# A change to a kernel

A Trainium2 kernel in Tile. Each change is traced through the code before it is run; then its result is given, and at the end why.

## The inputs

From the reference program:

~~~python
D_MODEL = 2048
BATCH = 1
SEQ = 256
DEPTH = 1
CHUNK = 64
D_MIX = D_MODEL
D_CONV = D_MIX // 2
D_SSM = D_MIX - D_CONV
CONV_WIDTH = 31
SSM_GROUP = 16
SSM_GROUPS = D_SSM // SSM_GROUP
SSM_STATE = 64
N_MEM = 256
MEM_HEADS = 4
MEM_HEAD_DIM = D_MODEL // MEM_HEADS
PEER_HEADS = 8
PEER_KEYS = 128
PEER_EXPERTS = PEER_KEYS * PEER_KEYS
PEER_DKEY = 128
PEER_HALF = PEER_DKEY // 2
PEER_TOPK = 16
PEER_BLOCK = 128
EPS = 1e-6
kernel_name = "hybrid_conv_s5_peer_memxattn"
F32 = jnp.float32
~~~

The reference program's inputs, by name, type and shape:

~~~text
x: float32 [1, 256, 2048]
mem: float32 [1, 256, 2048]
norm_mix_g: float32 [1, 2048]
w_in: float32 [1, 2048, 3072]
conv_w: float32 [1, 31, 1024]
conv_b: float32 [1, 1024]
conv_ln_g: float32 [1, 1024]
conv_ln_b: float32 [1, 1024]
ssm_lam_re: float32 [1, 64, 64]
ssm_lam_im: float32 [1, 64, 64]
ssm_log_dt: float32 [1, 64]
ssm_b_re: float32 [1, 64, 64, 16]
ssm_b_im: float32 [1, 64, 64, 16]
ssm_c_re: float32 [1, 64, 16, 64]
ssm_c_im: float32 [1, 64, 16, 64]
ssm_d: float32 [1, 1024]
ssm_glu_w: float32 [1, 1024, 1024]
grp_norm_conv_g: float32 [1, 1024]
grp_norm_ssm_g: float32 [1, 1024]
w_out: float32 [1, 2048, 2048]
norm_mem_g: float32 [1, 2048]
mem_norm_g: float32 [1, 2048]
w_q_mem: float32 [1, 2048, 2048]
w_kv_mem: float32 [1, 2048, 4096]
w_o_mem: float32 [1, 2048, 2048]
norm_ffn_g: float32 [1, 2048]
peer_w_q: float32 [1, 2048, 1024]
peer_keys: float32 [1, 8, 2, 128, 64]
peer_u: float32 [1, 16384, 2048]
peer_v: float32 [1, 16384, 2048]
final_norm_g: float32 [2048]
~~~

## The kernel

This version passes the check below. Parts that the changes do not touch are left out, as marked.

~~~python
import math
from contextlib import ExitStack
import concourse.bass as bass
import concourse.tile as tile
from concourse import mybir
from concourse.masks import make_identity
from concourse._compat import with_exitstack
F32 = mybir.dt.float32
F32R = mybir.dt.float32r
BF16 = mybir.dt.bfloat16
I32 = mybir.dt.int32
U32 = mybir.dt.uint32
AF = mybir.ActivationFunctionType
ALU = mybir.AluOpType
AX = mybir.AxisListType
PSUM = bass.MemoryType.PSUM
DRAM = bass.MemoryType.DRAM
P = 128
T = 256
NTT = T // P
D = 2048
KT = D // P
CH = 1024
CQ = CH // P
CW = 31
PAD = CW - 1
KG = 2
AHEAD = 500
S5_AHEAD = 700
NPAIR = 32
NS = 64
NH = 4
HD = D // NH
PH = 8
TOPK = 16
NSLOT = PH * TOPK
NB = 128
EPS = 1e-6
MAGIC = 12582912.0
TWO_PI_HI = 6.28125
TWO_PI_LO = 2.0 * math.pi - 6.28125
NEG = -3.0e38
GATHER_BUFS = 5
KD = 6
DU = KD * P
DG = D - DU
GROUPS = ((1, 1, 2, 2, 2), (2, 2, 2, 2))
GC = 576
GU = 64
DC = D - GC
COLS = [slice(c, min(c + 512, DC)) for c in range(0, DC, 512)]
NCH = len(COLS)
VG_BUFS = 6
VR_BUFS = 4
LRB = 4
NWHOLE = 1
POOL_M = 0
W_IN, W_K, W_V = True, True, True
TAIL_AT = 110
ROUTE_RATE = 2.9
DENSE_RATE = 1.0
BUILD_RATE = 2.9
R_X = "APAV"
R_BY = ("PAAA", "PAVPAPVA")
@with_exitstack
def trunk(ctx, tc, a, out, dbg=None):
    nc = tc.nc
    V, S, G, PE, SY = nc.vector, nc.scalar, nc.gpsimd, nc.tensor, nc.sync
    def bc(ap, shape):
        return ap.to_broadcast(shape)
    consts = ctx.enter_context(tc.tile_pool(name="consts", bufs=1))
    small = ctx.enter_context(tc.tile_pool(name="small", bufs=4))
    dram = ctx.enter_context(tc.tile_pool(name="dram", bufs=1, space=DRAM))
    ident = consts.tile([P, P], F32, name="ident")
    make_identity(nc, ident)
    ones = consts.tile([P, P], F32, name="ones")
    V.memset(ones, 1.0 / CH)
    eps_t = consts.tile([P, 1], F32, name="eps_t")
    V.memset(eps_t, EPS)
    iota = consts.tile([P, T], F32, name="iota")
    G.iota(iota.bitcast(I32), pattern=[[1, T]], base=0, channel_multiplier=0)
    V.tensor_copy(iota, iota.bitcast(I32))
    identb = consts.tile([P, P], BF16, name="identb")
    V.tensor_copy(identb, ident)
    negp = consts.tile([P, 1], F32, name="negp")
    G.iota(negp.bitcast(I32), pattern=[[0, 1]], base=0, channel_multiplier=-1)
    V.tensor_copy(negp, negp.bitcast(I32))
    h_dram = dram.tile([T, D], F32, name="h_dram")
    def split(hi, lo, src):
        S.copy(hi, src)
        V.tensor_sub(lo, src, hi.bitcast(F32))
    def row_bcast(vec):
        return bass.AP(tensor=vec.tensor, offset=vec.offset, ap=[[0, P], [1, D]])
    def rstd_of(dst, ssq, n):
        S.activation(dst, ssq, AF.Sqrt, bias=eps_t[: dst.shape[0]], scale=1.0 / n)
        V.reciprocal(dst, dst)
    def row_rstd(ssq, name):
        r = consts.tile([P, NTT], F32, name=name)
        V.tensor_reduce(r, ssq, axis=AX.X, op=ALU.add)
        rstd_of(r, r, D)
        return r
    wbx = ctx.enter_context(ExitStack())
    uctx = ctx.enter_context(ExitStack())
    with ExitStack() as wctx:
        atx = wctx.enter_context(ExitStack())
        wp = wctx.enter_context(tc.tile_pool(name="wp", bufs=3, side="right"))
        at = atx.enter_context(tc.tile_pool(name="at", bufs=1))
        psm = wctx.enter_context(tc.tile_pool(name="psm", bufs=3, space=PSUM))
        pst = wctx.enter_context(tc.tile_pool(name="pst", bufs=2, space=PSUM))
        def act_tiles(pool=None):
            pool = pool or at
            hi = [pool.tile([P, 4, T], F32R, name=f"aT_hi{j}") for j in range(KT // 4)]
            lo = [pool.tile([P, 4, T], F32R, name=f"aT_lo{j}") for j in range(KT // 4)]
            return hi, lo
        def whole_matmuls(ps, x, raw, j, begin, end, rows_out):
            for i in range(KG):
                k = (j - (KT // KG - NWHOLE)) * KG + i
                first, last = begin and i == 0, end and i == KG - 1
                if rows_out:
                    for tt in range(NTT):
                        PE.matmul(ps[tt], x[:, k, tt * P:(tt + 1) * P], raw[:, i, :], start=first, stop=last)
                else:
                    for cb in range(4):
                        PE.matmul(ps[cb // 2][:, cb % 2, :], raw[:, i, cb * P:(cb + 1) * P], x[:, k, :],
                                  start=first and cb % 2 == 0, stop=last and cb % 2 == 1, skip_group_check=True)
        def linear(x, w, c0, ncol, evac, rows_out, kt=KT, korder=None, pool_lo=False, ahead=AHEAD, whole=None):
            xh, xl = x
            js = korder or range(kt // KG)
            for n, c in enumerate(range(c0, c0 + ncol, 512)):
                ps = [psm.tile([P, 512] if rows_out else [P, 2, T], F32, name="mm", tag="mm") for _ in range(2)]
                for m, j in enumerate(js):
                    with tc.high_priority(offset=ahead):
                        raw = wp.tile([P, KG, 512], F32, name="w_raw", bufs=5)
                        SY.dma_start(raw, w[j * KG * P:(j + 1) * KG * P, c:c + 512].rearrange("(k p) c -> p k c", p=P))
                        full = whole is not None and j >= kt // KG - NWHOLE
                        if full:
                            whole_matmuls(ps, whole, raw, j, m == 0, m == len(js) - 1, rows_out)
                            continue
                        hi = wp.tile([P, KG, 512], F32R, name="w_hi")
                        lo = wp.tile([P, KG, 512], F32R, name="w_lo")
                        S.copy(hi, raw)
                        if pool_lo and m % 2 == POOL_M:
                            G.tensor_sub(raw, raw, hi.bitcast(F32))
                            S.copy(lo, raw)
                        else:
                            V.tensor_sub(lo, raw, hi.bitcast(F32))
                    for i in range(KG):
                        k = j * KG + i
                        first, last = m == 0 and i == 0, m == len(js) - 1 and i == KG - 1
                        ah, al = xh[k // 4][:, k % 4, :], xl[k // 4][:, k % 4, :]
                        if rows_out:
                            for tt in range(NTT):
                                o = ps[tt]
                                ts = slice(tt * P, (tt + 1) * P)
                                PE.matmul(o, ah[:, ts], hi[:, i, :], start=first, stop=False)
                                PE.matmul(o, ah[:, ts], lo[:, i, :], start=False, stop=False)
                                PE.matmul(o, al[:, ts], hi[:, i, :], start=False, stop=last)
                        else:
                            for cb in range(4):
                                o = ps[cb // 2][:, cb % 2, :]
                                wh = hi[:, i, cb * P:(cb + 1) * P]
                                wl = lo[:, i, cb * P:(cb + 1) * P]
                                PE.matmul(o, wh, ah, start=first and cb % 2 == 0, stop=False, skip_group_check=True)
                                PE.matmul(o, wh, al, start=False, stop=False, skip_group_check=True)
                                PE.matmul(o, wl, ah, start=False, stop=last and cb % 2 == 1, skip_group_check=True)
                for half in range(2):
                    evac(n, half, ps[half])
                yield n
        def run(g):
            for _ in g:
                pass
        h1_dram = dram.tile([P, NTT, D], F32, name="h1_dram")
        k_dram = dram.tile([P, KT, T], F32, name="k_dram")
        v_dram = dram.tile([P, NTT, D], F32, name="v_dram")
        with ExitStack() as mctx:
            rows = mctx.enter_context(tc.tile_pool(name="rows", bufs=1))
            mp = mctx.enter_context(tc.tile_pool(name="mp", bufs=1))
            s5w = mctx.enter_context(tc.tile_pool(name="s5w", bufs=2))
            psb = mctx.enter_context(tc.tile_pool(name="psb", bufs=1, space=PSUM))
            def load_norm(src, gain, name):
                ssq = consts.tile([P, NTT, 4], F32, name=f"ssq_{name}")
                x = act_tiles()
                xw = mp.tile([P, NWHOLE * KG, T], F32, name="x_whole")
                for n in range(4):
                    cs_ = slice(512 * n, 512 * n + 512)
                    xc = rows.tile([P, NTT, 512], F32, name="xc", bufs=2)
                    SY.dma_start(xc, src[:, cs_].rearrange("(t p) d -> p t d", p=P))
                    gb = rows.tile([P, 512], F32, name="gb", bufs=2)
                    SY.dma_start(gb, row_bcast(gain)[:, cs_])
                    for tt in range(NTT):
                        junk = rows.tile([P, 512], F32, name="sqj")
                        S.activation(junk, xc[:, tt, :], AF.Square, accum_out=ssq[:, tt, n:n + 1])
                    V.tensor_mul(xc, xc, bc(gb[:, None, :], [P, NTT, 512]))
                    for tt in range(NTT):
                        pt = pst.tile([P, 4, P], F32, name="pt", tag="pt")
                        for i in range(4):
                            PE.transpose(pt[:, i, :], xc[:, tt, i * P:(i + 1) * P], ident)
                        ts = slice(tt * P, (tt + 1) * P)
                        split(x[0][n][:, :, ts], x[1][n][:, :, ts], pt)
                        k0 = max(KT - NWHOLE * KG - 4 * n, 0)
# ... lines 201 to 203 left out
                r8 = small.tile([P, NTT], F32, name="r8")
                V.tensor_scalar(r8, r, float(CH), None, op0=ALU.mult)
                dg = mp.tile([P, NTT, P], F32, name="dg", bufs=1)
                pr = pst.tile([P, T], F32, name="pr", tag="pt")
                for tt in range(NTT):
                    V.tensor_scalar(dg[:, tt, :], ident, r8[:, tt:tt + 1], None, op0=ALU.mult)
                    PE.matmul(pr[:, tt * P:(tt + 1) * P], ones, dg[:, tt, :], start=tt == 0, stop=tt == 1,
                              skip_group_check=True)
                rb = mp.tile([P, T], F32, name="rstd_bc")
                V.tensor_copy(rb, pr)
                return x, xw, r, rb
            def scaled(dst, ps, rb):
                S.copy(dst, ps)
                G.tensor_mul(dst, dst, bc(rb[:, None, :], [P, 2, T]))
            xT, xW, _, rbx = load_norm(a["x"], a["norm_mix_g"], "x")
            uT = mp.tile([P, CQ, T], F32, name="uT")
            run(linear(xT, a["w_in"], 2 * CH, CH, lambda n, half, ps: V.tensor_mul(
                uT[:, 4 * n + 2 * half:4 * n + 2 * half + 2, :], ps, bc(rbx[:, None, :], [P, 2, T])), False, ahead=0))
            lamr = rows.tile([NPAIR, P], F32, name="lamr", tag="gb", bufs=2)
            SY.dma_start(lamr, a["ssm_lam_re"].rearrange("(j w) p -> j (w p)", w=2))
            lami = rows.tile([NPAIR, P], F32, name="lami", tag="gb", bufs=2)
            SY.dma_start(lami, a["ssm_lam_im"].rearrange("(j w) p -> j (w p)", w=2))
            ldt = mp.tile([NPAIR, 2], F32, name="ldt")
            SY.dma_start(ldt, a["ssm_log_dt"].rearrange("(j w) -> j w", w=2))
            dtt = mp.tile([NPAIR, 2], F32, name="dtt")
            S.activation(dtt, ldt, AF.Exp)
            pack = mp.tile([NPAIR, 4, P], F32, name="pack")
            dtb = bc(dtt[:, :, None], [NPAIR, 2, NS])
            V.tensor_copy(pack[:, 0, :], lamr)
            V.tensor_copy(pack[:, 1, :], lami)
# ... lines 234 to 237 left out
            ptp = pst.tile([P, 4, P], F32, name="pt", tag="pt")
            for i in range(4):
                PE.transpose(ptp[:, i, :NPAIR], pack[:, i, :], ident[:NPAIR, :NPAIR])
            lam = mp.tile([P, 4, NPAIR], F32, name="lam")
            V.tensor_copy(lam, ptp[:, :, :NPAIR])
            lr, li, er, ei = (lam[:, i, :] for i in range(4))
            sc = mp.tile([P, 16, NPAIR], F32, name="sc")
            def s(i):
                return sc[:, i, :]
            rad = mp.tile([P, NPAIR], F32, name="rad")
# ... lines 248 to 254 left out
            fh = mp.tile([P, NPAIR], F32R, name="fh")
            S.copy(fh, s(2))
            fl = mp.tile([P, NPAIR], F32, name="fl")
            V.tensor_sub(fl, s(2), fh.bitcast(F32))
            S.activation(s(3), s(2), AF.Sin, scale=6.283185)
            S.activation(s(4), s(2), AF.Sin, scale=math.pi)
            V.tensor_mul(s(5), s(4), s(4))
            V.tensor_scalar(s(5), s(5), -2.0, 1.0, op0=ALU.mult, op1=ALU.add)
# ... lines 263 to 278 left out
            BT = [mp.tile([P, 2, CQ, P], F32R, name=f"BT{i}") for i in range(2)]
            CT = mp.tile([P, 2, CQ, P], F32, name="CT")
            for half in range(2):
                js = slice(half * 16, half * 16 + 16)
                braw = rows.tile([P, 2, 16, 16], F32, name="braw", tag="xc", bufs=2)
                for i, nm in enumerate(("ssm_b_re", "ssm_b_im")):
                    SY.dma_start(braw[:, i], a[nm].rearrange("(j w) p h -> (w p) j h", w=2)[:, js, :])
                bbd = rows.tile([P, 2, 16, 2, 16], F32, name="bbd", tag="xc", bufs=2)
                V.memset(bbd, 0.0)
                tb = rows.tile([P, 2, 16, 16], F32, name="tb", tag="sqj")
                for i, (u, v, op) in enumerate(((cr, ci, ALU.subtract), (ci, cr, ALU.add))):
                    V.tensor_mul(tb[:, 0], braw[:, 0], bc(u[:, js, None], [P, 16, 16]))
                    V.tensor_mul(tb[:, 1], braw[:, 1], bc(v[:, js, None], [P, 16, 16]))
                    for w in range(2):
                        ws = slice(w * NS, (w + 1) * NS)
                        V.tensor_tensor(bbd[ws, i, :, w, :], tb[ws, 0], tb[ws, 1], op=op)
                for i in range(2):
                    pt = pst.tile([P, 4, P], F32, name="pt", tag="pt")
# ... lines 297 to 300 left out
            par_i = mp.tile([P, 1], I32, name="par_i")
            G.iota(par_i, pattern=[[0, 1]], base=0, channel_multiplier=1)
            V.tensor_scalar(par_i, par_i, 4, 1, op0=ALU.logical_shift_right, op1=ALU.bitwise_and)
            par = mp.tile([P, 2], F32, name="par")
            V.tensor_copy(par[:, 1:2], par_i)
            V.tensor_scalar(par[:, 0:1], par[:, 1:2], -1.0, 1.0, op0=ALU.mult, op1=ALU.add)
            for i, nm in enumerate(("ssm_c_re", "ssm_c_im")):
                craw = rows.tile([P, CQ, NS], F32, name="craw", tag="xc", bufs=2)
                SY.dma_start(craw, a[nm].rearrange("(q g) h p -> (g h) q p", q=CQ))
                cbd = rows.tile([P, CQ, 2, NS], F32, name="cbd", tag="xc", bufs=2)
# ... lines 311 to 313 left out
                for hh in range(2):
                    pt = pst.tile([P, 4, P], F32, name="pt", tag="pt")
                    for q in range(4):
                        PE.transpose(pt[:, q, :], cbd[:, hh * 4 + q].rearrange("p w s -> p (w s)"), ident)
                    S.copy(CT[:, i, hh * 4:hh * 4 + 4, :], pt)
            vecs = mp.tile([6 * CQ, P], F32, name="vecs")
            for i, nm in enumerate(("conv_b", "conv_ln_g", "conv_ln_b", "grp_norm_conv_g", "grp_norm_ssm_g",
                                    "ssm_d")):
                SY.dma_start(vecs[i * CQ:(i + 1) * CQ, :], a[nm].rearrange("(q p) -> q p", p=P))
            cw = rows.tile([CW, CH], F32, name="cw", tag="xc", bufs=2)
            SY.dma_start(cw, a["conv_w"])
            pt = pst.tile([P, 4, P], F32, name="pt", tag="pt")
            PE.transpose(pt[:, 0, :6 * CQ], vecs, ident[:6 * CQ, :6 * CQ])
            colv = mp.tile([P, 6, CQ], F32, name="colv")
            V.tensor_copy(colv.rearrange("p a q -> p (a q)"), pt[:, 0, :6 * CQ])
            cwT = mp.tile([P, CQ, CW], F32, name="cwT")
            for hh in range(2):
                pt = pst.tile([P, 4, P], F32, name="pt", tag="pt")
                for q in range(4):
                    qq = hh * 4 + q
                    PE.transpose(pt[:, q, :CW], cw[:, qq * P:(qq + 1) * P], ident[:CW, :CW])
                V.tensor_copy(cwT[:, hh * 4:hh * 4 + 4, :], pt[:, :, :CW])
            iot_c = mp.tile([P, T], F32, name="iot_c")
            V.tensor_scalar(iot_c, iota, -float(P), None, op0=ALU.add)
            cpad = mp.tile([P, CQ, PAD + T], F32, name="cpad")
            V.memset(cpad[:, :, :PAD], 0.0)
            def ev_a(n):
                return lambda _, half, ps: scaled(cpad[:, 4 * n + 2 * half:4 * n + 2 * half + 2, PAD:], ps, rbx)
            def ev_g(n):
                def f(_, half, ps):
                    sg = s5w.tile([P, 2, T], F32, name="sg", tag="sg")
                    scaled(sg, ps, rbx)
                    S.activation(sg, sg, AF.Sigmoid)
                    o = cpad[:, 4 * n + 2 * half:4 * n + 2 * half + 2, PAD:]
                    V.tensor_mul(o, o, sg)
                return f
            def s5_tables(q):
                shp = [P, 4, T]
                v = sn = s5w.tile(shp, F32, name="sn")
                w = s5w.tile(shp, F32, name="ph_w", bufs=1)
                n = cs = s5w.tile(shp, F32, name="cs")
                for i in range(4):
                    S.activation(v[:, i, :], iot_c, AF.Copy, scale=fh.bitcast(F32)[:, 4 * q + i:4 * q + i + 1])
                    S.activation(w[:, i, :], iot_c, AF.Copy, scale=fl[:, 4 * q + i:4 * q + i + 1])
                G.tensor_add(n, v, w)
                G.tensor_scalar(n, n, 1.0, MAGIC, op0=ALU.mult, op1=ALU.add)
# ... lines 360 to 362 left out
                V.tensor_scalar(v, v, 0.5, -0.5, op0=ALU.min, op1=ALU.max)
                S.activation(cs, v, AF.Sin, scale=math.pi)
                S.activation(sn, v, AF.Sin, scale=6.283185)
                S.activation(cs, cs, AF.Square, scale=math.sqrt(2.0))
                S.activation(cs, cs, AF.Copy, scale=-1.0, bias=1.0)
                return sn, cs
            def s5_body(q, tables):
                sn, cs = tables
                shp = [P, 4, T]
                zr = s5w.tile(shp, F32, name="zr", tag="s5a")
                zi = s5w.tile(shp, F32, name="zi", tag="s5b")
                t1 = s5w.tile(shp, F32, name="t1", tag="s5c", bufs=1)
                t2 = s5w.tile(shp, F32, name="t2", tag="s5d", bufs=1)
                uh, ul = (s5w.tile([P, T], F32R, name=nm, bufs=1) for nm in ("uh", "ul"))
                split(uh, ul, uT[:, q, :])
                for hh in range(2):
                    hs = slice(2 * hh, 2 * hh + 2)
                    bu = psb.tile([P, 2, 2, T], F32, name="bu")
                    for i in range(2):
                        for jj in range(2):
                            jl = 2 * hh + jj
                            ps = slice(32 * jl, 32 * jl + 32)
                            for b, x, st, sp in ((0, uh, True, False), (0, ul, False, False), (1, uh, False, True)):
                                PE.matmul(bu[:, jj, i, :], BT[b][ps, i, q, :], x[ps, :], start=st, stop=sp)
                    V.tensor_mul(zr[:, hs], bu[:, :, 0], cs[:, hs])
# ... lines 388 to 397 left out
                t3 = s5w.tile(shp, F32, name="t3", tag="s5c", bufs=1)
                t4 = s5w.tile(shp, F32, name="t4", tag="s5d", bufs=1)
# ... lines 400 to 403 left out
                yp = psb.tile([P, T], F32, name="yp")
# ... lines 405 to 411 left out
            def s5_next():
                q = s5["q"]
                if q < CQ:
                  with tc.high_priority(offset=S5_AHEAD):
                    now = s5["tables"]
                    s5["tables"] = s5_tables(q + 1) if q + 1 < CQ else None
                    s5_body(q, now)
                    s5["q"] = q + 1
# ... lines 420 to 425 left out
            def ev_k(n, half, ps):
                t = s5w.tile([P, 2, T], F32, name="kv_ev", tag="sg")
                scaled(t, ps, rbm)
                SY.dma_start(k_dram[:, 4 * n + 2 * half:4 * n + 2 * half + 2, :], t)
            def ev_v(n, tt, ps):
                t = s5w.tile([P, 512], F32, name="kv_ev", tag="sg")
                S.activation(t, ps, AF.Copy, scale=rstd_e[:, tt:tt + 1])
                SY.dma_start(v_dram[:, tt, 512 * n:512 * n + 512], t)
            for _ in linear(memT, a["w_kv_mem"], 0, D, ev_k, False, pool_lo=True, whole=memW if W_K else None):
                s5_next()
            kv_v = linear(memT, a["w_kv_mem"], D, D, ev_v, True, pool_lo=True, whole=memW if W_V else None)
            run(kv_v)
            for j in range(2):
                z = uT[:, 4 * j:4 * j + 4, :]
                S.activation(z, z, AF.Gelu_apprx_tanh)
            def chan_sum(parts):
                ps = pst.tile([P, T], F32, name="chs", tag="pt")
                for q in range(CQ):
                    PE.matmul(ps, ones, parts[q // 4][:, q % 4, :], start=q == 0, stop=q == CQ - 1)
                return ps
            def squares(src):
                out = []
                for j in range(2):
                    t = s5w.tile([P, 4, T], F32, name="sqh", tag="s5b")
                    S.activation(t, src[:, 4 * j:4 * j + 4, :], AF.Square)
                    out.append(t)
                return out
            def chan_rstd(ps):
                r = mp.tile([P, T], F32, name="ch_r", bufs=2)
                S.activation(r, ps, AF.Sqrt, bias=eps_t, scale=1.0)
                V.reciprocal(r, r)
                return r
            def group_norm(src, col, hi, lo):
                r = chan_rstd(chan_sum(squares(src)))
                for j in range(2):
                    for q in range(4 * j, 4 * j + 4):
                        V.scalar_tensor_tensor(src[:, q, :], src[:, q, :], colv[:, col, q:q + 1], r, op0=ALU.mult,
                                               op1=ALU.mult)
                    split(hi[j], lo[j], src[:, 4 * j:4 * j + 4, :])
            zs = ([s5w.tile([P, 4, T], F32R, name="zh", tag="sn") for _ in range(2)],
                  [s5w.tile([P, 4, T], F32R, name="zl", tag="cs") for _ in range(2)])
            for j in range(2):
                split(zs[0][j], zs[1][j], uT[:, 4 * j:4 * j + 4, :])
            def ev_glu(n, half, ps):
                sg = s5w.tile([P, 2, T], F32, name="sg", tag="sg")
                S.activation(sg, ps, AF.Sigmoid)
                o = uT[:, 4 * n + 2 * half:4 * n + 2 * half + 2, :]
                V.tensor_mul(o, o, sg)
# ... lines 474 to 476 left out
            def ev_half(n, tt, ps):
                t = rows.tile([P, 512], F32, name="xh", tag="xc", bufs=2)
                cs_ = slice(512 * n, 512 * n + 512)
                SY.dma_start(t, a["x"][tt * P:(tt + 1) * P, cs_])
                V.tensor_add(t, t, ps)
                SY.dma_start(h1_dram[:, tt, cs_], t)
            run(linear(yT, a["w_out"], 0, D, ev_half, True, korder=list(range(4, 8))))
            acc = mp.tile([P, CQ, T], F32, name="acc")
            for k in range(CW):
# ... lines 486 to 497 left out
            for q in range(CQ):
                S.activation(acc[:, q, :], acc[:, q, :], AF.Silu, bias=colv[:, 2, q:q + 1],
                             scale=colv[:, 1, q:q + 1])
            group_norm(acc, 3, yT[0][:2], yT[1][:2])
        at2 = wctx.enter_context(tc.tile_pool(name="at2", bufs=1, side="right", reuse_waits="tile"))
        psa = wctx.enter_context(tc.tile_pool(name="psa", bufs=2, space=PSUM))
        with ExitStack() as actx:
            ap_ = actx.enter_context(tc.tile_pool(name="ap", bufs=1, reuse_waits="tile"))
            h = ap_.tile([P, NTT, D], F32, name="h")
            for n in range(4):
                SY.dma_start(h[:, :, 512 * n:512 * n + 512], h1_dram[:, :, 512 * n:512 * n + 512])
            def gained(x, gain, ssq, spill=None):
                gbs = {}
                def ev(n, tt, ps):
                    cs_ = slice(512 * n, 512 * n + 512)
                    if tt == 0:
                        gbs[n] = ap_.tile([P, 512], F32, name="gb", bufs=2)
# ... lines 515 to 517 left out
                    hg = ap_.tile([P, 512], F32, name="hg", bufs=3)
# ... lines 519 to 524 left out
                    junk = ap_.tile([P, 512], F32, name="sqj")
                    S.activation(junk, o, AF.Square, accum_out=ssq[:, tt, n:n + 1])
                    pt = pst.tile([P, 4, P], F32, name="pt", tag="pt")
                    for i in range(4):
                        PE.transpose(pt[:, i, :], hg[:, i * P:(i + 1) * P], ident)
                    ts = slice(tt * P, (tt + 1) * P)
                    split(x[0][n][:, :, ts], x[1][n][:, :, ts], pt)
                return ev
            ssq_m = consts.tile([P, NTT, 4], F32, name="ssq_m")
            hT = act_tiles(at2)
            ev_h = gained(hT, a["norm_mem_g"], ssq_m)
            run(linear(yT, a["w_out"], 0, D, ev_h, True, korder=list(range(4))))
            rstd_m = row_rstd(ssq_m, "rstd_m")
            isc = 1.0 / math.sqrt(HD)
# ... lines 539 to 542 left out
            def hi_lo(shape, name):
                return [ap_.tile(shape, F32R, name=f"{name}{i}", bufs=1) for i in range(2)]
            def ev_q(hd, half, ps):
                if half == 0:
                    kT = hi_lo([P, 4, T], "kT")
                    vN = hi_lo([P, NTT, HD], "vN")
                    for x, src in ((kT, k_dram[:, 4 * hd:4 * hd + 4, :]), (vN, v_dram[:, :, hd * HD:(hd + 1) * HD])):
                        raw = ap_.tile(list(src.shape), F32, name="kv_raw", bufs=2)
                        SY.dma_start(raw, src)
                        split(*x, raw)
                    qTs[hd] = hi_lo([P, 4, T], "qT"), kT, vN
                qT, kT, vN = qTs[hd]
                split(qT[0][:, 2 * half:2 * half + 2, :], qT[1][:, 2 * half:2 * half + 2, :], ps)
                if half == 0:
                    return
                pT = hi_lo([P, NTT, T], "pT")
                for lt in range(NTT):
                    ls = slice(lt * P, (lt + 1) * P)
                    ss = psa.tile([P, T], F32, name="ss")
                    for k in range(4):
                        for x, y in terms:
                            PE.matmul(ss, qT[x][:, k, ls], kT[y][:, k, :], start=k == 0 and x + y == 0,
                                      stop=k == 3 and x == 1)
                    st = small.tile([P, 4], F32, name="sm_st")
                    V.reduce_max(st[:, 0:1], ss, axis=AX.X)
                    V.tensor_scalar(st[:, 1:2], st[:, 0:1], rstd_m[:, lt:lt + 1], -1.0, op0=ALU.mult, op1=ALU.mult)
                    e = ap_.tile([P, T], F32, name="e", bufs=2)
                    S.activation(e, ss, AF.Exp, bias=st[:, 1:2], scale=rstd_m[:, lt:lt + 1], accum_out=st[:, 2:3])
                    V.reciprocal(st[:, 3:4], st[:, 2:3])
                    V.tensor_scalar(e, e, st[:, 3:4], None, op0=ALU.mult)
                    pt = pst.tile([P, NTT, P], F32, name="ppt", tag="pt")
                    for mt in range(NTT):
                        PE.transpose(pt[:, mt, :], e[:, mt * P:(mt + 1) * P], ident)
                    split(pT[0][:, :, ls], pT[1][:, :, ls], pt)
                for d2 in range(2):
                    po = psa.tile([P, 2, T], F32, name="po", tag="ss")
                    for di in range(2):
                        d0 = (2 * d2 + di) * P
                        for mt in range(NTT):
                            for x, y in terms:
                                PE.matmul(po[:, di, :], vN[x][:, mt, d0:d0 + P], pT[y][:, mt, :],
                                          start=mt == 0 and di == 0 and x + y == 0,
                                          stop=mt == NTT - 1 and di == 1 and x == 1, skip_group_check=True)
                    split(oT[0][hd][:, 2 * d2:2 * d2 + 2, :], oT[1][hd][:, 2 * d2:2 * d2 + 2, :], po)
            kraw = ap_.tile([P, PH, 2, NS], F32, name="kraw")
            for hh in range(PH):
                SY.dma_start(kraw[:, hh], a["peer_keys"][hh].rearrange("s n k -> n s k"))
            kbd = at2.tile([P, PH, 2, P], F32, name="kbd")
            V.memset(kbd, 0.0)
            for g in range(2):
                pt = pst.tile([P, 4, P], F32, name="pt", tag="pt")
                for i in range(4):
                    PE.transpose(pt[:, i, :], kraw[:, 4 * g + i].rearrange("n s k -> n (s k)"), ident)
                V.tensor_copy(kbd[:NS, 4 * g:4 * g + 4, 0, :], pt[:NS])
                V.tensor_copy(kbd[NS:, 4 * g:4 * g + 4, 1, :], pt[NS:])
            run(linear(hT, a["w_q_mem"], 0, D, ev_q, False))
            ssq_f = consts.tile([P, NTT, 4], F32, name="ssq_f")
            fT = act_tiles(at2)
            hg_dram = dram.tile([P, NTT, D], F32, name="hg_dram")
            run(linear(oT, a["w_o_mem"], 0, D, gained(fT, a["norm_ffn_g"], ssq_f, hg_dram), True))
            rstd_f = row_rstd(ssq_f, "rstd_f")
        atx.close()
        ffn = wctx.enter_context(tc.tile_pool(name="ffn", bufs=1, side="right"))
        wb_p = wbx.enter_context(tc.tile_pool(name="wb_p", bufs=1))
        WB = wb_p.tile([P, NB, P], F32, name="WB")
        spare = [NB * P]
        def host(n):
            spare[0] -= n
            return WB.rearrange("p b t -> p (b t)")[:, spare[0]:spare[0] + n]
        rt = uctx.enter_context(tc.tile_pool(name="rt", bufs=1))
        up = uctx.enter_context(tc.tile_pool(name="up", bufs=1))
        gp = uctx.enter_context(tc.tile_pool(name="gp", bufs=GATHER_BUFS))
        hnF = up.tile([P, NTT, DG], F32, name="hnF")
        hnT = up.tile([P, KD, T], F32, name="hnT")
        eqs = [host(2 * TOPK * TOPK) for _ in range(2)]
        cands = host(2 * TOPK * TOPK)
        top_r = [host(n * PH * TOPK) for n in (2, 2, 2, 1, 2, 2)]
        sco = [host(PH * 2 * P).rearrange("p (h s n) -> p h s n", h=PH, s=2) for _ in range(NTT)][::-1]
        free_blocks = spare[0] // P
        def ev_pq(n, half, ps):
            qp = ffn.tile([P, 2, T], F32, name="qp", bufs=2)
            S.copy(qp, ps)
            hh = 4 * n + 2 * half
            for tt in range(NTT):
                ss = psa.tile([P, 2, 2 * P], F32, name="ss")
                for i in range(2):
                    PE.matmul(ss[:, i, :], qp[:, i, tt * P:(tt + 1) * P], kbd[:, hh + i].rearrange("p s n -> p (s n)"),
                              start=i == 0, stop=i == 1, skip_group_check=True)
                S.activation(sco[tt][:, hh:hh + 2].rearrange("p h s n -> p h (s n)"), ss, AF.Copy,
                             scale=rstd_f[:, tt:tt + 1])
        run(linear(fT, a["peer_w_q"], 0, PH * P, ev_pq, False))
        r8 = small.tile([P, NTT], F32, name="r8")
        V.tensor_scalar(r8, rstd_f, float(CH), None, op0=ALU.mult)
        dg = ffn.tile([P, NTT, P], F32, name="dg")
        pr = pst.tile([P, T], F32, name="pr", tag="pt")
        for tt in range(NTT):
            V.tensor_scalar(dg[:, tt, :], ident, r8[:, tt:tt + 1], None, op0=ALU.mult)
            PE.matmul(pr[:, tt * P:(tt + 1) * P], ones, dg[:, tt, :], start=tt == 0, stop=tt == 1,
                      skip_group_check=True)
        rbf = ffn.tile([P, T], F32, name="rbf")
        S.copy(rbf, pr)
        for n in range((KD + 3) // 4):
            w = min(KD - 4 * n, 4)
            o = hnT[:, 4 * n:4 * n + w, :]
            G.tensor_add(o, fT[0][n].bitcast(F32)[:, :w, :], fT[1][n].bitcast(F32)[:, :w, :])
            G.tensor_mul(o, o, bc(rbf[:, None, :], [P, w, T]))
        for tt in range(NTT):
            part = hnF[:, tt, :]
            SY.dma_start(part, hg_dram[:, tt, DU:])
            S.activation(part, part, AF.Copy, scale=rstd_f[:, tt:tt + 1])
    class Route:
        def __init__(self, tt):
            self.tt = tt
            self.mx, self.ix, self.ixf = (x.rearrange("p (h s k) -> p h s k", h=PH, s=2) for x in top_r[:3])
            self.pos = top_r[3].rearrange("p (h k) -> p h k", h=PH).bitcast(U32)
            self.ab, self.abf = (x.rearrange("p (s h k) -> p s h k", s=2, h=PH) for x in top_r[4:])
            self.ix, self.ab = self.ix.bitcast(U32), self.ab.bitcast(U32)
            self.tm = rt.tile([P, PH, TOPK], F32, name="tm", bufs=2)
            self.II = rt.tile([P, 2, PH, TOPK], F32, name="II", bufs=2)
            self.idx = rt.tile([P, PH, TOPK], I32, name="idx", bufs=2)
            self.uidx = rt.tile([P, PH, TOPK], I32, name="uidx", bufs=2)
            self.act = rt.tile([P, NSLOT], F32, name="act", bufs=2)
        def top16(self, vals, m16, i16):
            V.max(m16[:, 0:8], vals)
            yield
            V.max_index(i16[:, 0:8], m16[:, 0:8], vals)
            yield
            V.match_replace(vals, m16[:, 0:8], vals, NEG)
            yield
            V.max(m16[:, 8:16], vals)
            yield
            V.max_index(i16[:, 8:16], m16[:, 8:16], vals)
            yield
        def heads(self, g):
            start = sum(GROUPS[self.tt][:g])
            return start, GROUPS[self.tt][g]
        def group(self, g):
            h0, GH = self.heads(g)
            hs = slice(h0, h0 + GH)
            mx, ix, ixf, ab, abf, II, pos = self.mx, self.ix, self.ixf, self.ab, self.abf, self.II, self.pos
            for hh in range(h0, h0 + GH):
                for sd in range(2):
                    yield from self.top16(sco[self.tt][:, hh, sd, :], mx[:, hh, sd, :], ix[:, hh, sd, :])
            V.tensor_copy(ixf[:, hs], ix[:, hs])
            cand = cands[:, :GH * TOPK * TOPK].rearrange("p (h c) -> p h c", h=GH)
            for i in range(GH):
                hh = h0 + i
                shp = [P, TOPK, TOPK]
                V.tensor_tensor(cand[:, i, :].rearrange("p (x y) -> p x y", x=TOPK),
                                bc(mx[:, hh, 0, :, None], shp), bc(mx[:, hh, 1, None, :], shp), op=ALU.add)
                yield
                yield from self.top16(cand[:, i, :], self.tm[:, hh, :], pos[:, hh, :])
            V.tensor_scalar(ab[:, 0, hs], pos[:, hs], 4, None, op0=ALU.logical_shift_right)
            V.tensor_scalar(ab[:, 1, hs], pos[:, hs], 15, None, op0=ALU.bitwise_and)
            V.tensor_copy(abf[:, :, hs], ab[:, :, hs])
            for sd in range(2):
                eq = eqs[sd][:, :GH * TOPK * TOPK].rearrange("p (h k x) -> p h k x", h=GH, k=TOPK)
                shp = [P, GH * TOPK, TOPK]
                V.tensor_tensor(eq.rearrange("p h k x -> p (h k) x"),
                                bc(abf[:, sd, hs].rearrange("p h k -> p (h k)")[:, :, None], shp),
                                bc(iota[:, None, :TOPK], shp), op=ALU.is_equal)
                yield
                G.tensor_mul(eq, eq, bc(ixf[:, hs, sd, None, :], [P, GH, TOPK, TOPK]))
                yield
                V.tensor_reduce(II[:, sd, hs], eq, axis=AX.X, op=ALU.add)
                yield
            V.scalar_tensor_tensor(self.idx[:, hs], II[:, 0, hs], float(P), II[:, 1, hs], op0=ALU.mult, op1=ALU.add)
            V.tensor_scalar(self.uidx[:, hs], self.idx[:, hs], float(D // GU), float(DU // GU), op0=ALU.mult,
                            op1=ALU.add)
        def gates(self):
            gate = rt.tile([P, PH, TOPK], F32, name="gate")
            gs = rt.tile([P, 2, PH], F32, name="gs")
            V.tensor_sub(gate, self.tm, bc(self.tm[:, :, 0:1], [P, PH, TOPK]))
            S.activation(gate, gate, AF.Exp)
            yield
            V.tensor_reduce(gs[:, 0], gate, axis=AX.X, op=ALU.add)
            V.reciprocal(gs[:, 1], gs[:, 0])
            V.tensor_mul(gate, gate, bc(gs[:, 1, :, None], [P, PH, TOPK]))
            V.tensor_scalar(vidx[self.tt], self.idx.rearrange("p h k -> p (h k)"), float(D // GU), float(DC // GU),
                            op0=ALU.mult, op1=ALU.add)
            self.i2b = rt.tile([P, NSLOT], BF16, name="i2b", bufs=2)
            S.copy(self.i2b, self.II[:, 1].rearrange("p h k -> p (h k)"))
            yield
            pt = psu.tile([P, 3, P], F32, name="ptc", tag="pw")
# ... lines 727 to 729 left out
            self.tr = lr_p.tile([P, 3, P], F32, name="tr", bufs=2)
            S.copy(self.tr, pt)
            self.cT = lr_p.tile([P, P], F32, name="cT", bufs=2)
            self.dn = lr_p.tile([P, P], F32, name="dn", bufs=2)
            yield
        def act_rows(self):
            pt = psu.tile([P, P], F32, name="ptc", tag="pw")
            PE.transpose(pt, self.act, ident)
            self.aT = lr_p.tile([P, P], F32, name="aT", bufs=2)
            S.copy(self.aT, pt)
        def weigh(self, ts):
            dn = self.dn[:, ts]
            V.tensor_add(dn, dn, self.aT[:, ts])
            S.activation(dn, dn, AF.Gelu_apprx_tanh)
            V.tensor_mul(self.cT[:, ts], dn, self.tr[:, 0, ts])
        def coefs(self):
            pt = psu.tile([P, P], F32, name="ptc", tag="pw")
            PE.transpose(pt, self.cT, ident)
            S.copy(coef[self.tt], pt)
        def dots(self, g, each):
            table = a["peer_u"].rearrange("e (q c) -> (e q) c", c=GU)
            h0, GH = self.heads(g)
            for hh in range(h0, h0 + GH):
                for k in range(TOPK):
                    u = gp.tile([P, DG], F32, name="u")
                    G.indirect_dma_start(out=u, out_offset=None, in_=table,
                                         in_offset=bass.IndirectOffsetOnAxis(ap=self.uidx[:, hh, k:k + 1], axis=0))
                    j = hh * TOPK + k
                    V.scalar_tensor_tensor(u, u, 1.0, hnF[:, self.tt, :], op0=ALU.mult, op1=ALU.mult,
                                           accum_out=self.act[:, j:j + 1])
                    each()
    coef = [consts.tile([P, NSLOT], F32, name=f"coef{tt}") for tt in range(NTT)]
    vidx = [consts.tile([P, NSLOT], I32, name=f"vidx{tt}") for tt in range(NTT)]
    wa_p = ctx.enter_context(tc.tile_pool(name="wa_p", bufs=1, side="right", reuse_waits="tile"))
    lr_x = ctx.enter_context(ExitStack())
    lr_p = lr_x.enter_context(tc.tile_pool(name="lr_p", bufs=LRB, side="right", reuse_waits="tile"))
    psx = ctx.enter_context(ExitStack())
    psu = psx.enter_context(tc.tile_pool(name="psu", bufs=2, space=PSUM))
    W = [wa_p.tile([P, NB, P], F32, name="WA"), WB]
    def dense():
        for b in range(NB):
            if b == free_blocks - free_blocks % 2:
                run(routing)
            raw = lr_p.tile([P, DU], F32, name="raw", bufs=4)
            SY.dma_start(raw, a["peer_u"][b * P:(b + 1) * P, :DU])
            pt = psu.tile([P, KD, P], F32, name="ut")
            for k in range(KD):
                PE.transpose(pt[:, k, :], raw[:, k * P:(k + 1) * P], ident)
            ut = lr_p.tile([P, KD, P], F32, name="ut", bufs=2)
            S.copy(ut, pt)
            if b % 2 == 0:
                ps = psu.tile([P, 2, T], F32, name="sy")
            for k in range(KD):
                PE.matmul(ps[:, b % 2, :], ut[:, k, :], hnT[:, k, :], start=k == 0 and b % 2 == 0,
                          stop=k == KD - 1 and b % 2 == 1, skip_group_check=True)
            if b % 2:
                for tt in range(NTT):
                    S.copy(W[tt][:, b - 1:b + 1, :], ps[:, :, tt * P:(tt + 1) * P])
            yield
    def one_hot(R, i1T, t, by):
        if by == "P":
            G.tensor_scalar(R, iota[:, :P], i1T[:, t:t + 1], 1.0, op0=ALU.is_equal, op1=ALU.mult)
        elif by == "A":
            S.activation(R, iota[:, :P], AF.Abs, bias=i1T[:, t:t + 1], scale=-1.0)
            S.activation(R, R, AF.Relu, bias=1.0, scale=-1.0)
        else:
            V.tensor_scalar(R, iota[:, :P], i1T[:, t:t + 1], None, op0=ALU.is_equal)
    def extract(route, g):
        R = lr_p.tile([P, 4, P], F32, name="R", tag="raw", bufs=4)
        pb = psu.tile([P, 4, P], F32, name="pb", tag="ut")
        for i in range(4):
            PE.matmul(pb[:, i, :], bc(identb[:, 4 * g + i:4 * g + i + 1], [P, P]), route.i2b, start=i == 0, stop=i == 3,
                      skip_group_check=True)
            one_hot(R[:, i, :], route.tr[:, 1], 4 * g + i, R_X[i])
        yield
        E = lr_p.tile([P, 4, P], F32, name="E", tag="ut", bufs=2)
        S.activation(E, pb, AF.Abs, bias=negp[:, 0:1], scale=1.0)
        S.activation(E, E, AF.Relu, bias=1.0, scale=-1.0)
        yield
        y = psu.tile([P, 4, P], F32, name="y", tag="sy")
        for i in range(4):
            PE.matmul(y[:, i, :], E[:, i, :], W[route.tt][:, :, 4 * g + i], start=i == 0, stop=i == 3,
                      skip_group_check=True)
        yield
        for i in range(4):
            junk = lr_p.tile([P, P], BF16, name="junk", bufs=1)
# ... lines 816 to 819 left out
    def build(route, g, R=None, by=None):
        i1T, i2T = route.tr[:, 1], route.tr[:, 2]
        if by:
            R = lr_p.tile([P, 4, P], F32, name="R", tag="raw", bufs=4)
        pw = psu.tile([P, 4, P], F32, name="pw")
        for i in range(4):
            t = 4 * g + i
            L = lr_p.tile([P, P], F32, name="L")
            if by:
                one_hot(R[:, i, :], i1T, t, by[t % len(by)])
            V.tensor_scalar(L, iota[:, :P], i2T[:, t:t + 1], route.cT[:, t:t + 1], op0=ALU.is_equal, op1=ALU.mult)
            PE.matmul(pw[:, i, :], L, R[:, i, :], start=i == 0, stop=i == 3, skip_group_check=True)
            if i % 2:
                yield
# ... lines 834 to 836 left out
    def route_all():
        for tt in range(NTT):
            if tt:
                routes[tt] = Route(tt)
            for g in range(len(GROUPS[tt])):
                yield from routes[tt].group(g)
                ready.add((tt, g))
    class Pace:
        def __init__(self, gen, rate):
            self.gen, self.rate, self.due = gen, rate, 0.0
        def __call__(self):
            self.due += self.rate
            while self.due >= 1.0:
                self.due -= 1.0
                next(self.gen, None)
    def settle():
# ... lines 853 to 857 left out
        for g in range(P // 4):
            R = yield from extract(r, g)
            r.weigh(slice(4 * g, 4 * g + 4))
            if last:
                yield from build(r, *last)
# ... lines 863 to 873 left out
    dense_gen = dense()
    paces = (Pace(routing, ROUTE_RATE), Pace(dense_gen, DENSE_RATE))
    def each_a():
        for p in paces:
            p()
# ... lines 879 to 890 left out
    routes[1].act_rows()
    routes[1].weigh(slice(0, P))
    for g in range(P // 4):
        run(build(routes[1], g, by=R_BY[1]))
    routes[1].coefs()
    uctx.close()
    vraw_p = ctx.enter_context(tc.tile_pool(name="vraw_p", bufs=VR_BUFS, reuse_waits="tile"))
    psx.close()
    lr_x.close()
    pacc_a = ctx.enter_context(tc.tile_pool(name="pacc_a", bufs=1, space=PSUM, reuse_waits="tile"))
    vs = ctx.enter_context(tc.tile_pool(name="vs", bufs=2, reuse_waits="tile"))
    vg = ctx.enter_context(tc.tile_pool(name="vg", bufs=VG_BUFS, reuse_waits="tile"))
    pacc_b = ctx.enter_context(tc.tile_pool(name="pacc_b", bufs=1, space=PSUM, reuse_waits="tile"))
    acc = [p.tile([P, NCH, 512], F32, name="acc") for p in (pacc_a, pacc_b)]
    accg = [vs.tile([P, GC], F32, name=f"accg{tt}", bufs=1) for tt in range(NTT)]
    for tt in range(NTT):
        SY.dma_start(accg[tt], h_dram[tt * P:(tt + 1) * P, DC:])
    def gathered():
        table = a["peer_v"].rearrange("e (q c) -> (e q) c", c=GU)
        for tt in range(NTT):
            for j in range(NSLOT):
                v = vg.tile([P, GC], F32, name="v")
                G.indirect_dma_start(out=v, out_offset=None, in_=table,
                                     in_offset=bass.IndirectOffsetOnAxis(ap=vidx[tt][:, j:j + 1], axis=0))
                V.scalar_tensor_tensor(accg[tt], v, coef[tt][:, j:j + 1], accg[tt], op0=ALU.mult, op1=ALU.add)
                yield
    def used(tt, i):
        b = 8 + i * (D // P)
        return W[tt][:, b:b + D // P, :].rearrange("p b t -> p (b t)")
    h3, sq = ([used(tt, i) for tt in range(NTT)] for i in range(2))
    gF = used(0, 2)
    def load_tail():
        SY.dma_start(gF, row_bcast(a["final_norm_g"]))
        for tt in range(NTT):
            SY.dma_start(h3[tt][:, :DC], h_dram[tt * P:(tt + 1) * P, :DC])
    gathering = gathered()
    done = 0
    for b in range(NB):
        if b == TAIL_AT:
            load_tail()
        wh = vs.tile([P, NTT, P], F32R, name="wh")
        wl = vs.tile([P, NTT, P], F32R, name="wl")
        for tt in range(NTT):
            split(wh[:, tt, :], wl[:, tt, :], W[tt][:, b, :])
        vr = vraw_p.tile([P, DC], F32, name="vr")
        SY.dma_start(vr, a["peer_v"][b * P:(b + 1) * P, :DC])
        vh = vs.tile([P, DC], F32R, name="vh")
        vl = vs.tile([P, DC], F32R, name="vl")
        split(vh, vl, vr)
        for tt in range(NTT):
# ... lines 941 to 948 left out
    for tt in range(NTT):
        st = small.tile([P, NCH + 3], F32, name="rms_st")
# ... lines 951 to 958 left out
        rstd_of(st[:, NCH + 2:NCH + 3], st[:, NCH + 1:NCH + 2], D)
        for c, cs_ in enumerate([slice(DC, D)] + COLS):
            if c % 2:
                S.activation(sq[tt][:, cs_], h3[tt][:, cs_], AF.Copy, scale=st[:, NCH + 2:NCH + 3])
            else:
                V.tensor_scalar(sq[tt][:, cs_], h3[tt][:, cs_], st[:, NCH + 2:NCH + 3], None, op0=ALU.mult)
            SY.dma_start(out[tt * P:(tt + 1) * P, cs_], sq[tt][:, cs_])
_SHAPES = {
    "x": (T, D), "mem": (T, D), "norm_mix_g": (D,), "w_in": (D, 3 * CH), "conv_w": (CW, CH), "conv_b": (CH,),
    "conv_ln_g": (CH,), "conv_ln_b": (CH,), "ssm_lam_re": (64, NS), "ssm_lam_im": (64, NS), "ssm_log_dt": (64,),
    "ssm_b_re": (64, NS, 16), "ssm_b_im": (64, NS, 16), "ssm_c_re": (64, 16, NS), "ssm_c_im": (64, 16, NS),
    "ssm_d": (CH,), "ssm_glu_w": (CH, CH), "grp_norm_conv_g": (CH,), "grp_norm_ssm_g": (CH,), "w_out": (D, D),
    "norm_mem_g": (D,), "mem_norm_g": (D,), "w_q_mem": (D, D), "w_kv_mem": (D, 2 * D), "w_o_mem": (D, D),
    "norm_ffn_g": (D,), "peer_w_q": (D, PH * P), "peer_keys": (PH, 2, P, NS), "peer_u": (P * P, D),
    "peer_v": (P * P, D), "final_norm_g": (D,),
}
def kernel(**inputs):
# ... lines 976 to 980 left out
    for name, shape in _SHAPES.items():
        arr = np.ascontiguousarray(inputs[name]).reshape(shape)
        arrays[f"in_{name}"] = arr
        aps[name] = nc.dram_tensor(f"in_{name}", shape, F32, kind="ExternalInput").ap()
    out = nc.dram_tensor("out_0", (T, D), F32, kind="ExternalOutput").ap()
    with tile.TileContext(nc, schedule_with_timeline_sim=True) as tc:
        trunk(tc, aps, out)
    r = run_bass_kernel_spmd(nc, [arrays], core_ids=[0])
    return r.results[0]["out_0"].reshape(1, T, D)
~~~

## The check

Each version is built for the chip and then run in the instruction-level simulator with its race detector on. The run must end, and the outputs must be finite and agree with the reference within bounds. A version can fail by a data race, a semaphore race, a deadlock, NaN or inf, wrong values, a read of memory that it has not written, or a refusal by the build. The simulator fills memory that was never written with NaN and refuses most reads of bytes that still belong to an earlier tile. Tile gives a tile its slot at its first write; tiles of one tag take their slots in the order in which the code first writes them, while other ready work may be reordered; a deadlock over slots is found when the kernel is built.

## Change 1, to the kernel above

~~~diff
--- before.py
+++ after.py
@@ -41,7 +41,7 @@
 TWO_PI_LO = 2.0 * math.pi - 6.28125
 NEG = -3.0e38
 GATHER_BUFS = 5
-KD = 6
+KD = 4
 DU = KD * P
 DG = D - DU
 GROUPS = ((1, 1, 2, 2, 2), (2, 2, 2, 2))
@@ -58,7 +58,7 @@
 W_IN, W_K, W_V = True, True, True
 TAIL_AT = 110
 ROUTE_RATE = 2.9
-DENSE_RATE = 1.0
+DENSE_RATE = 1.3
 BUILD_RATE = 2.9
 R_X = "APAV"
 R_BY = ("PAAA", "PAVPAPVA")
@@ -587,14 +587,12 @@
             kraw = ap_.tile([P, PH, 2, NS], F32, name="kraw")
             for hh in range(PH):
                 SY.dma_start(kraw[:, hh], a["peer_keys"][hh].rearrange("s n k -> n s k"))
-            kbd = at2.tile([P, PH, 2, P], F32, name="kbd")
-            V.memset(kbd, 0.0)
+            kT8 = at2.tile([P, PH, P], F32, name="kT8")
             for g in range(2):
                 pt = pst.tile([P, 4, P], F32, name="pt", tag="pt")
                 for i in range(4):
                     PE.transpose(pt[:, i, :], kraw[:, 4 * g + i].rearrange("n s k -> n (s k)"), ident)
-                V.tensor_copy(kbd[:NS, 4 * g:4 * g + 4, 0, :], pt[:NS])
-                V.tensor_copy(kbd[NS:, 4 * g:4 * g + 4, 1, :], pt[NS:])
+                V.tensor_copy(kT8[:, 4 * g:4 * g + 4, :], pt)
             run(linear(hT, a["w_q_mem"], 0, D, ev_q, False))
             ssq_f = consts.tile([P, NTT, 4], F32, name="ssq_f")
             fT = act_tiles(at2)
@@ -623,23 +621,25 @@
             qp = ffn.tile([P, 2, T], F32, name="qp", bufs=2)
             S.copy(qp, ps)
             hh = 4 * n + 2 * half
-            for tt in range(NTT):
-                ss = psa.tile([P, 2, 2 * P], F32, name="ss")
-                for i in range(2):
-                    PE.matmul(ss[:, i, :], qp[:, i, tt * P:(tt + 1) * P], kbd[:, hh + i].rearrange("p s n -> p (s n)"),
-                              start=i == 0, stop=i == 1, skip_group_check=True)
-                S.activation(sco[tt][:, hh:hh + 2].rearrange("p h s n -> p h (s n)"), ss, AF.Copy,
-                             scale=rstd_f[:, tt:tt + 1])
+            for sd in range(2):
+                ss = psa.tile([P, NTT, 2, P], F32, name="ss")
+                ks = slice(sd * NS, sd * NS + NS)
+                for tt in range(NTT):
+                    for i in range(2):
+                        PE.matmul(ss[:, tt, i, :], qp[ks, i, tt * P:(tt + 1) * P], kT8[ks, hh + i, :],
+                                  start=tt + i == 0, stop=tt + i == 2, skip_group_check=True)
+                for tt in range(NTT):
+                    S.activation(sco[tt][:, hh:hh + 2, sd, :], ss[:, tt], AF.Copy, scale=rstd_f[:, tt:tt + 1])
         run(linear(fT, a["peer_w_q"], 0, PH * P, ev_pq, False))
         r8 = small.tile([P, NTT], F32, name="r8")
         V.tensor_scalar(r8, rstd_f, float(CH), None, op0=ALU.mult)
-        dg = ffn.tile([P, NTT, P], F32, name="dg")
+        dg = ffn.tile([P, NTT, P], F32, name="dg", tag="rbf")
         pr = pst.tile([P, T], F32, name="pr", tag="pt")
         for tt in range(NTT):
             V.tensor_scalar(dg[:, tt, :], ident, r8[:, tt:tt + 1], None, op0=ALU.mult)
             PE.matmul(pr[:, tt * P:(tt + 1) * P], ones, dg[:, tt, :], start=tt == 0, stop=tt == 1,
                       skip_group_check=True)
-        rbf = ffn.tile([P, T], F32, name="rbf")
+        rbf = ffn.tile([P, T], F32, name="rbf", tag="qp", bufs=2)
         S.copy(rbf, pr)
         for n in range((KD + 3) // 4):
             w = min(KD - 4 * n, 4)
~~~

### Trace

1. The hunks, in the diff's order.
 - `KD = 4`: DU goes 768 → 512 and DG 1280 → 1536. It touches `hnF`, `hnT`, `u`, `raw`, both `ut` tiles, `uidx` and the loops over KD.
 - `DENSE_RATE = 1.3`: how often `dense_gen` advances per gathered row.
 - `kbd` (with its memset and two copies) becomes `kT8` [P, 8, 128], written by one copy per g.
 - `ev_pq`: matmuls over 64 partitions, looped over `sd`; `ss` becomes [P, 2, 2, 128]; four scaled copies per half instead of two.
 - `dg` takes tag "rbf"; `rbf` takes tag "qp" with bufs=2.

2. KD in the gather. `uidx = idx*(D // GU) + DU // GU` is idx*32 + 8. In units of 64 elements this starts at idx*2048 + 512. `u` holds 1536 elements, so the read ends at idx*2048 + 2048, the exact end of the expert's row. For idx = 16383 the index is 524264, exact in fp32, and the read ends at the table's last element. The dense half reads `peer_u[..., :DU]`, columns 0 to 511. The two halves cover 2048 columns once each.

3. KD in the activations. `range((KD + 3) // 4)` is one trip, w = 4, so `hnT[:, 0:4]` is written in full from `fT[.][0]`, and `dense` reads k = 0..3. `hnF` loads `hg_dram[:, tt, DU:]`, now columns 512 to 2047. Were columns 512 to 767 ever spilled? The spill lines of `gained` are left out. The printed evaluator works on 512-column blocks with `hg` as [P, 512], and the old code already needed columns from 768, inside block n = 1. A spill by blocks covers 512 on; a spill cut by DU follows the constant. No printed line shows a gap.

4. KD in PSUM. `pt` in `dense` was 6*128*4 = 3072 bytes, two banks; it is now 2048, one bank. Tag "ut" shares with `pb` [P, 4, P], also 2048. `psu` uses at most 2 slots each of "ut", "sy" and "pw": 6 banks rather than 8. Four transposes sit in one bank, each on its own 128 columns, and nothing accumulates there. The `sy` group begins at k = 0 on even b and ends at k = 3 on odd b; b odd, k = 0 has no start and finds its columns' bits cleared by the even block's start, so it overwrites. Later k add. That holds for the shorter loop.

5. Space while `ffn` is live, in bytes per partition. `hnF` 10240 → 12288 (+2048); `hnT` 6144 → 4096 (−2048); `u` 5*5120 → 5*6144 (+5120); `kbd` 8192 → `kT8` 4096 (−4096); `ffn` was 2*2048 + 1024 + 1024 and is now 2*2048 + 1024 (−1024). The sum is 0. The sizes are all multiples of 1024, so padding does not break the balance.
 In the dense phase: +5120 from `up` and `gp`; `lr_p` tag "raw" 4*3072 → 4*2048 (−4096), tag "ut" 2*3072 → 2*2048 (−2048). The sum is −1024. During `ap_` only the 4096-byte shrinkage of `at2` applies. No phase needs more than the version that fits.

6. `kT8` contents. After the transpose, `pt` partition s*64 + k holds key component k of side s, columns n. The copy `V.tensor_copy(kT8[:, 4 * g:4 * g + 4, :], pt)` writes all 128 partitions of heads 0–3, then 4–7. The memset existed only for the zero halves of `kbd`; with no zero half there is no unwritten byte. No other printed line names `kbd`.

7. New matmuls. For sd = 1, `qp[64:128, i, ...]` meets `kT8[64:128, hh + i, :]`: both operands start at partition 64, contraction 64, output 128 tokens by 128 keys. Is partition 64 a legal row start? The Trainium skill's TensorE page has tile positions at 0/32/64/96, taken from the operands' start partitions. Both start alike, so the position agrees.
 Values: the old product summed 64 real terms and 64 zeros per side; the new one drops the zeros.

8. Accumulate flags in `ss`. Trips (tt, i): (0,0) start; (0,1) and (1,0) neither; (1,1) stop. The tile is 2*2*128*4 = 2048 bytes, one bank. The start clears the bits of that bank over all four quadrants, since the output has 128 partitions. Each remaining trip writes its own 128 columns with clear bits and overwrites. No two accumulate together.

9. Row tiles. sd = 0 and sd = 1 run on different row halves of the array and may overlap in time. The Trainium skill's PSUM page says that different row tiles writing one bank × quadrant at once collide. Do they share a bank? `ss` is created inside `for sd in range(2)`, so each row half has its own tile, and `psa` has bufs=2, each a whole bank. Within one tile all four matmuls use the same `ks`. When the next half takes sd = 0's slot back, its first matmul must wait for the two ScalarE reads, which themselves followed the earlier matmuls. Full-row `po` tenants were read by `split` before release. The collision is excluded.

10. Evacuation. `sco[tt][:, hh:hh + 2, sd, :]` is [P, 2, 128] with a row step of 256; `ss[:, tt]` is [P, 2, 128]. Over n = 0..1, half = 0..1, hh takes 0, 2, 4, 6; with both sd every element of `sco` is written before `top16` reads it. `rstd_f[:, tt:tt + 1]` is the scale of the right tokens. ScalarE may read PSUM.

11. Tags in `ffn`. Write order in "qp": four `qp` tiles, then `rbf`. `rbf` needs the slot of the third `qp`, whose readers are matmuls of `ev_pq` already issued and dependent on nothing later. `dg` owns "rbf" alone, one slot, read by the matmuls into `pr`; `S.copy(rbf, pr)` follows. Could `dg` and `rbf` wait on each other? They are in different tags despite the crossed names, so no cycle. `rbf` needs 1024 bytes of a 2048-byte slot.

12. DENSE_RATE. WB hosts take 1024 + 512 + 1408 + 4096 = 7040 elements, so `free_blocks` = 9344 // 128 = 73 and the guard fires at b = 72. At 1.3 that is near row 55 rather than 72. `run(routing)` there finishes every route before WB's block 72 is stored, as before; routing is not executing when called, since `each_a` steps the two paces in turn. Block 73 begins the hosts, and Tile orders its store after the last host reader. 128 rows give about 166 steps for 128 blocks; `next(self.gen, None)` tolerates the surplus. Earlier completion of W only helps the later `extract` reads. First-write order in "raw", "ut", "sy" stays dense-internal b by b. Parts of `settle` and the lines before `routes[1].act_rows()` are left out; nothing printed depends on the old rate.

13. Weighing. Space balances to zero at the tight point, the column split is consistent, and the operands are legal. The riskiest new access is the 64-row matmul pair on different row tiles; it is closed by `ss = psa.tile(...)` standing inside the `sd` loop. Residual risk lies in the unseen spill lines of `gained` and the unseen pacing lines. The forecast is that the version passes.

Verdict before the run: it passes the check (chance of passing: 87 in 100).

### Result

The version passed the check.

## Why change 1 passed

A near version failed with a data race:

~~~text
PsumBankConflict: PSUM bank conflict (core 0): PE WRITE(ss_7970) and the earlier PE WRITE(ss_7970) both use PSUM bank 5, partitions 0-31, and nothing orders them: the earlier instruction is PE instruction #4813 and engine PE is only synchronized with PE instructions through #4803. PSUM collision: two Tensor Engine matmuls from different row tiles (stationary operands at SBUF partitions 0 and 64, tiling mode 64x128) write the same PSUM bank quadrant (partitions 0-127 and 0-127) without ordering. The PE array runs different row tiles of one tiling mode concurrently; on trn2 this is NRT error 1004 (PSUM_COLLISION) at 4 or more fp32 columns per matmul and silently wrong sums at 1-2 columns.
[cut]
~~~

From that version to this one:

~~~diff
--- before.py
+++ after.py
@@ -622,13 +622,13 @@
             S.copy(qp, ps)
             hh = 4 * n + 2 * half
-            for tt in range(NTT):
-                ss = psa.tile([P, 2, 2, P], F32, name="ss")
-                for i in range(2):
-                    for sd in range(2):
-                        ks = slice(sd * NS, sd * NS + NS)
-                        PE.matmul(ss[:, i, sd, :], qp[ks, i, tt * P:(tt + 1) * P], kT8[ks, hh + i, :],
-                                  start=i + sd == 0, stop=i + sd == 2, skip_group_check=True)
-                S.activation(sco[tt][:, hh:hh + 2], ss, AF.Copy,
-                             scale=rstd_f[:, tt:tt + 1])
+            for sd in range(2):
+                ss = psa.tile([P, NTT, 2, P], F32, name="ss")
+                ks = slice(sd * NS, sd * NS + NS)
+                for tt in range(NTT):
+                    for i in range(2):
+                        PE.matmul(ss[:, tt, i, :], qp[ks, i, tt * P:(tt + 1) * P], kT8[ks, hh + i, :],
+                                  start=tt + i == 0, stop=tt + i == 2, skip_group_check=True)
+                for tt in range(NTT):
+                    S.activation(sco[tt][:, hh:hh + 2, sd, :], ss[:, tt], AF.Copy, scale=rstd_f[:, tt:tt + 1])
         run(linear(fT, a["peer_w_q"], 0, PH * P, ev_pq, False))
         r8 = small.tile([P, NTT], F32, name="r8")
~~~

The risky place is the split of the key product into two 64-row matmuls. `qp[ks, ...]` and `kT8[ks, ...]` start at partition 0 for `sd` 0 and at 64 for `sd` 1, so they are two row tiles, which the array may run at once.

The deciding rule is on the Trainium skill's PSUM page and in the message: two TensorE writes from different row tiles of one tiling mode must not meet in one bank × quadrant without ordering. Queue order alone does not prevent it.

The near version created `ss` per `tt` and looped `for sd in range(2)` inside it, so matmuls from partitions 0 and 64 wrote one 2048-byte tile, hence one bank. The message reports this: both writes go to `ss_7970`, bank 5, "stationary operands at SBUF partitions 0 and 64".

Here `ss = psa.tile([P, NTT, 2, P], F32, name="ss")` stands inside the `sd` loop. Each tile receives one `ks` only, and two live tiles take separate banks. A reused slot waits for the ScalarE reads of its earlier tenant, which depend on that tenant's matmuls.

In the starting kernel `kbd` was padded with zeros to 128 rows, so every score matmul used the full array and the key product had no row tiles. On a chip the passing version is not run.

The trace in hindsight. The forecast was right. Step 9 decided it: it named the collision of row tiles and closed it with the tile made inside the `sd` loop, which is the place where the near version failed. Step 8 adds that the one start per tile clears the bits and each later matmul overwrites its own columns.

The zero balance of step 5, index 524264 of step 2 and `free_blocks` = 73 of step 12 recount correctly.

Step 3 rested on left-out spill lines of `gained`, and step 12 partly on left-out pacing lines. The simulator pass settles both for this build.

To carry over. When a zero-padded full-height matmul is split into 64-row halves, check that matmuls whose operands start at partitions 0 and 64 do not write one PSUM bank × quadrant without ordering, since disjoint columns of one bank are not enough.
